# A change to a kernel

A Trainium2 kernel in Tile for eight cores. Each change is traced through the code before it is run; then its result is given, and at the end why.

## The reference

~~~python
import jax, jax.numpy as jnp
from jax import lax
import numpy as np
D_MODEL = 1024
BATCH = 1
SEQ = 2048
DEPTH = 1
MEM_LEN = 256
N_MIXERS = 2
CHUNK = 64
NORM_EPS = 1e-6
GLA_HEADS = 4
GLA_DK = (D_MODEL // 2) // GLA_HEADS
GLA_DV = D_MODEL // GLA_HEADS
GLA_GATE_RANK = 16
GLA_TAU = 16.0
HGRN_EXPAND = 128
HGRN_HEADS = D_MODEL // HGRN_EXPAND
HGRN_DF = HGRN_EXPAND
HGRN_FDIM = HGRN_HEADS * HGRN_DF
HGRN_DI = D_MODEL // HGRN_HEADS
XA_HEADS = 4
XA_DH = 128
XA_DIM = XA_HEADS * XA_DH
MLP_HIDDEN = 4 * D_MODEL
MIX_OUT_DIM = D_MODEL + XA_DIM
GLA_SPLITS = (GLA_HEADS * GLA_DK, GLA_HEADS * GLA_DK, GLA_HEADS * GLA_DV, GLA_GATE_RANK, D_MODEL, XA_DIM)
HGRN_SPLITS = (HGRN_FDIM, HGRN_FDIM, D_MODEL, D_MODEL, XA_DIM)
GLA_IN_DIM = sum(GLA_SPLITS)
HGRN_IN_DIM = sum(HGRN_SPLITS)
kernel_name = "hybrid_gla_hgrn2_memxattn_sqrelu"
def rms_norm(x, gain):
    x32 = x.astype(jnp.float32)
    y = x32 * lax.rsqrt(jnp.mean(x32 * x32, axis=-1, keepdims=True) + NORM_EPS)
    return (y * gain.astype(jnp.float32)).astype(x.dtype)
def split_cols(a, sizes):
    idx = [int(v) for v in np.cumsum(sizes)[:-1]]
    return jnp.split(a, idx, axis=-1)
def chunked_gated_linear_attention(q, k, v, log_decay):
    B, T, H, dk = q.shape
    dv = v.shape[-1]
    n = T // CHUNK
    def to_chunks(a):
        return a.astype(jnp.float32).reshape(B, n, CHUNK, H, a.shape[-1]).transpose(1, 0, 3, 2, 4)
    causal = jnp.tril(jnp.ones((CHUNK, CHUNK), dtype=bool))[None, None, :, :, None]
    def step(S, inp):
        qb, kb, vb, gb = inp
        b = jnp.cumsum(gb, axis=2)
        rel = jnp.exp(jnp.where(causal, b[:, :, :, None, :] - b[:, :, None, :, :], -jnp.inf))
        attn = jnp.einsum('bhtd,bhsd,bhtsd->bhts', qb, kb, rel)
        o = (jnp.einsum('bhtd,bhdv->bhtv', qb * jnp.exp(b), S)
             + jnp.einsum('bhts,bhsv->bhtv', attn, vb))
        b_last = b[:, :, -1, :]
        S = (jnp.exp(b_last)[..., None] * S
             + jnp.einsum('bhsd,bhsv->bhdv', kb * jnp.exp(b_last[:, :, None, :] - b), vb))
        return S, o
    S0 = jnp.zeros((B, H, dk, dv), jnp.float32)
    _, o = lax.scan(step, S0, (to_chunks(q), to_chunks(k), to_chunks(v), to_chunks(log_decay)))
    return o.transpose(1, 0, 3, 2, 4).reshape(B, T, H, dv)
def gla_branch(h, w_in, w_gate2, b_gate, out_gain):
    B, T, _ = h.shape
    q, k, v, g_lr, r, xq = split_cols(h @ w_in, GLA_SPLITS)
    q = q.reshape(B, T, GLA_HEADS, GLA_DK) * (GLA_DK ** -0.5)
    k = k.reshape(B, T, GLA_HEADS, GLA_DK)
    v = v.reshape(B, T, GLA_HEADS, GLA_DV)
    z = (g_lr @ w_gate2 + b_gate).astype(jnp.float32)
    log_alpha = (jax.nn.log_sigmoid(z) / GLA_TAU).reshape(B, T, GLA_HEADS, GLA_DK)
    o = chunked_gated_linear_attention(q, k, v, log_alpha)
    o = rms_norm(o, out_gain) * jax.nn.silu(r.astype(jnp.float32)).reshape(B, T, GLA_HEADS, GLA_DV)
    return o.reshape(B, T, D_MODEL).astype(h.dtype), xq
def hgrn2_branch(h, w_in, lower_bound, out_gain):
    B, T, _ = h.shape
    q, f, i, g, xq = split_cols(h @ w_in, HGRN_SPLITS)
    q = jax.nn.silu(q).reshape(B, T, HGRN_HEADS, HGRN_DF) * (HGRN_DF ** -0.5)
    lb = lower_bound.astype(jnp.float32)
    forget = lb + (1.0 - lb) * jax.nn.sigmoid(f.astype(jnp.float32))
    k = (1.0 - forget).reshape(B, T, HGRN_HEADS, HGRN_DF)
    log_f = jnp.log(forget).reshape(B, T, HGRN_HEADS, HGRN_DF)
    i = i.reshape(B, T, HGRN_HEADS, HGRN_DI)
    o = chunked_gated_linear_attention(q, k, i, log_f)
    o = rms_norm(o, out_gain) * jax.nn.silu(g.astype(jnp.float32)).reshape(B, T, HGRN_HEADS, HGRN_DI)
    return o.reshape(B, T, D_MODEL).astype(h.dtype), xq
def memory_cross_attention(xq, m, w_kv):
    B, T, _ = xq.shape
    km, vm = split_cols(m @ w_kv, (XA_DIM, XA_DIM))
    qh = xq.reshape(B, T, XA_HEADS, XA_DH)
    km = km.reshape(B, -1, XA_HEADS, XA_DH)
    vm = vm.reshape(B, -1, XA_HEADS, XA_DH)
    scores = jnp.einsum('bthd,bmhd->bhtm', qh, km).astype(jnp.float32) * (XA_DH ** -0.5)
    p = jax.nn.softmax(scores, axis=-1).astype(vm.dtype)
    out = jnp.einsum('bhtm,bmhd->bthd', p, vm)
    return out.reshape(B, T, XA_DIM)
def sq_relu_mlp(h, w_up, w_down):
    u = jax.nn.relu(h @ w_up)
    return (u * u) @ w_down
def setup_float32(seed: int = 0) -> dict:
    key = jax.random.key(0)
    ks = jax.random.split(key, 20)
    n_gla = len(range(0, DEPTH, N_MIXERS))
    n_hgrn = len(range(1, DEPTH, N_MIXERS))
    f32 = jnp.float32
    def w(k, shape, fan_in):
        return jax.random.normal(k, shape, f32) * (fan_in ** -0.5)
    def gain(k, shape):
        return 1.0 + 0.02 * jax.random.normal(k, shape, f32)
    return {
        "x": jax.random.normal(ks[0], (BATCH, SEQ, D_MODEL), f32),
        "mem": jax.random.normal(ks[1], (BATCH, MEM_LEN, D_MODEL), f32),
        "norm_mix": gain(ks[2], (DEPTH, D_MODEL)),
        "norm_mem": gain(ks[3], (DEPTH, D_MODEL)),
        "w_kv": w(ks[4], (DEPTH, D_MODEL, 2 * XA_DIM), D_MODEL),
        "w_out": w(ks[5], (DEPTH, MIX_OUT_DIM, D_MODEL), MIX_OUT_DIM),
        "norm_mlp": gain(ks[6], (DEPTH, D_MODEL)),
        "w_up": w(ks[7], (DEPTH, D_MODEL, MLP_HIDDEN), D_MODEL),
        "w_down": w(ks[8], (DEPTH, MLP_HIDDEN, D_MODEL), MLP_HIDDEN),
        "gla_w_in": w(ks[9], (n_gla, D_MODEL, GLA_IN_DIM), D_MODEL),
        "gla_w_gate2": w(ks[10], (n_gla, GLA_GATE_RANK, GLA_HEADS * GLA_DK), GLA_GATE_RANK),
        "gla_b_gate": 0.1 * jax.random.normal(ks[11], (n_gla, GLA_HEADS * GLA_DK), f32),
        "gla_out_gain": gain(ks[12], (n_gla, GLA_DV)),
        "hgrn_w_in": w(ks[13], (n_hgrn, D_MODEL, HGRN_IN_DIM), D_MODEL),
        "hgrn_lower_bounds": 0.1 * jax.random.normal(ks[14], (DEPTH, HGRN_FDIM), f32),
        "hgrn_out_gain": gain(ks[15], (n_hgrn, HGRN_DI)),
        "final_norm": gain(ks[16], (D_MODEL,)),
    }
def reference_float32(x, mem, norm_mix, norm_mem, w_kv, w_out, norm_mlp, w_up, w_down,
              gla_w_in, gla_w_gate2, gla_b_gate, gla_out_gain,
              hgrn_w_in, hgrn_lower_bounds, hgrn_out_gain, final_norm):
    p = jax.nn.softmax(hgrn_lower_bounds.astype(jnp.float32), axis=0)
    lower_bounds = jnp.cumsum(p, axis=0) - p[0]
    for i in range(DEPTH):
        j = i // N_MIXERS
        h = rms_norm(x, norm_mix[i])
        m = rms_norm(mem, norm_mem[i])
        if i % N_MIXERS == 0:
            y_mix, xq = gla_branch(h, gla_w_in[j], gla_w_gate2[j], gla_b_gate[j], gla_out_gain[j])
        else:
            y_mix, xq = hgrn2_branch(h, hgrn_w_in[j], lower_bounds[i], hgrn_out_gain[j])
        y_mem = memory_cross_attention(xq, m, w_kv[i])
        x = x + jnp.concatenate([y_mix, y_mem.astype(y_mix.dtype)], axis=-1) @ w_out[i]
        x = x + sq_relu_mlp(rms_norm(x, norm_mlp[i]), w_up[i], w_down[i])
    return rms_norm(x, final_norm)
_drawn_inputs = setup_float32
def setup_float32(seed=0):
    import zlib
    import numpy as np
    out = dict(_drawn_inputs(seed))
    spreads = {}
    factors = {'norm_mix': 2.81,
     'norm_mem': 8.0,
     'norm_mlp': 9.997,
     'gla_out_gain': 18.874,
     'final_norm': 8.103}
    for name, (base, spread) in spreads.items():
        noise = np.random.default_rng([zlib.crc32(name.encode()), seed]).standard_normal(out[name].shape)
        drawn = base * np.exp(spread * noise) if base else spread * noise
        out[name] = __import__('jax').numpy.asarray(drawn.astype(out[name].dtype))
    for name, factor in factors.items():
        out[name] = (out[name] * factor).astype(out[name].dtype)
    return out
def setup_inputs():
    return {k: jnp.asarray(v).astype(jnp.bfloat16) for k, v in setup_float32(0).items()}
def reference(**inputs):
    out = reference_float32(**{k: v.astype(jnp.float32) for k, v in inputs.items()})
    return jax.tree.map(lambda v: v.astype(jnp.bfloat16), out)
~~~

## The kernel

This version passes the check below.

~~~python
from contextlib import ExitStack
import numpy as np
import concourse.bass as bass
import concourse.tile as tile
from concourse import mybir
from concourse.libnrt import PhysicalAddress
from concourse.replica_groups import get_dma_mask_from_physical, logical_to_physical_core_id
BF = mybir.dt.bfloat16
F32 = mybir.dt.float32
ALU = mybir.AluOpType
ACTF = mybir.ActivationFunctionType
AX = mybir.AxisListType
ENG = mybir.EngineType
P = 128
D = 1024
KT = D // P
TOK = 256
NT = TOK // P
H = 4
DV = 256
EPS = 1e-6
ITAU = 1.0 / 16.0
QS = float(P) ** -0.5
LIM = 1100.0
GROUPS = [list(range(8))]
EIGHT = ("core_a", "core_b", "hbm")
def input_shard_spec():
    return {
        "x": (None, EIGHT, None),
        "mem": (None, EIGHT, None),
        "w_kv": (None, None, EIGHT),
    }
def kernel(tc: tile.TileContext, ins: dict, outs: list) -> None:
    nc = tc.nc
    V, S, G, T = nc.vector, nc.scalar, nc.gpsimd, nc.tensor
    out = outs[0]
    w_in = ins["gla_w_in"][0].rearrange("(k p) c -> p k c", p=P)
    w_out = ins["w_out"][0].rearrange("(k p) c -> p k c", p=P)
    w_up = ins["w_up"][0].rearrange("(k p) c -> p k c", p=P)
    w_down = ins["w_down"][0].rearrange("(k p) c -> p k c", p=P)
    half = np.zeros((8, P, 2), np.float32)
    half[:4, :, 0] = 1.0
    half[4:, :, 1] = 1.0
    half_d = nc.inline_tensor(half.reshape(8 * P, 2), name="half")
    with ExitStack() as es:
        cst = es.enter_context(tc.sbuf_pool(name="cst", bufs=1))
        wp = es.enter_context(tc.sbuf_pool(name="wp", bufs=10))
        ps = es.enter_context(tc.psum_pool(name="ps", bufs=8))
        sm = es.enter_context(tc.sbuf_pool(name="sm", bufs=4))
        tr = es.enter_context(tc.sbuf_pool(name="tr", bufs=9))
        gla_es = ExitStack()
        gl = gla_es.enter_context(tc.sbuf_pool(name="gl", bufs=1))
        es.enter_context(tc.manual_schedule(
            engines={ENG.PE, ENG.Activation, ENG.DVE, ENG.Pool, ENG.SP}))
        def b2(shape, dt=BF):
            return tr.tile(shape, dt, name="b2")
        def f4(shape, dt):
            return gl.tile(shape, dt, name="f4", bufs=4)
        def bank(dt=F32):
            return ps.tile([P, 512 if dt == F32 else 1024], dt, name="bank")
        loads = []
        gates = []
        flag = cst.tile([1, 2], F32, name="flag")
        def load(dst, src, ahead=2):
            i = nc.sync.dma_start(out=dst, in_=src)
            while gates:
                tc.add_manual_dep(
                    i.ins, gates.pop().ins.name,
                    mybir.DependencyInfo(mybir.DependencyClass.Sync, mybir.DependencyReason.DATA),
                    reason="exchange ahead of weights",
                )
            if len(loads) >= ahead:
                tc.add_manual_dep(
                    i.ins, loads[-ahead].ins.name,
                    mybir.DependencyInfo(mybir.DependencyClass.Sync, mybir.DependencyReason.DATA),
                    reason="bounded load queue",
                )
            loads.append(i)
            return i
        xn = cst.tile([P, NT, D], BF, name="xn")
        xv = ins["x"][0].rearrange("(t p) d -> p t d", p=P)
        for c in range(2):
            nc.sync.dma_start(out=xn[:, :, c * 512 : c * 512 + 512], in_=xv[:, :, c * 512 : c * 512 + 512])
        rows = cst.tile([32, P], BF, name="rows")
        S.dma_start(out=rows[0:8, :], in_=ins["norm_mix"][0].rearrange("(k p) -> k p", p=P))
        S.preload_act_table_set("natural_log_exp_and_others")
        wg2 = cst.tile([P, 512], BF, name="wg2")
        w_g = cst.tile([P, KT, 32], BF, name="w_g")
        zero = cst.tile([P, P], BF, name="zero")
        V.memset(zero[:], 0.0)
        V.memset(wg2[:], 0.0)
        V.memset(w_g[:], 0.0)
        S.dma_start(out=wg2[16:17, :], in_=ins["gla_b_gate"][:])
        def win(c0):
            w = wp.tile([P, KT, 512], BF, name="w")
            load(w[:], w_in[:, :, c0 : c0 + 512])
            return w
        w_k = wp.tile([P, KT, 512], BF, name="w")
        for c in range(4):
            load(w_k[:, 2 * c : 2 * c + 2, :], w_in[:, 2 * c : 2 * c + 2, 512:1024], 4)
            if c == 1:
                memn = gl.tile([32, D], BF, name="memn")
                load(memn[:], ins["mem"][0], 4)
            if c == 2:
                with nc.allow_non_contiguous_dma("narrow gate projection"):
                    load(w_g[:, :, 0:16], w_in[:, :, 2048:2064], 4)
        w_v = [wp.tile([P, KT, 512], BF, name="w") for _ in range(2)]
        for n in range(2):
            for c in range(2):
                load(
                    w_v[n][:, 4 * c : 4 * c + 4, :],
                    w_in[:, 4 * c : 4 * c + 4, 1024 + n * 512 : 1536 + n * 512], 4,
                )
        wkv = gl.tile([P, KT, P], BF, name="wkv")
        load(wkv[:], ins["w_kv"][0].rearrange("(k p) c -> p k c", p=P))
        w_q = win(0)
        w_xq = win(3088)
        def wrow(src, c):
            w = wp.tile([P, 4, D], BF, name="w")
            load(w[:], src[:, 4 * c : 4 * c + 4, :])
            return w
        def gate_next(on):
            gates.append(on)
        ones = cst.tile([P, TOK], F32, name="ones")
        V.memset(ones[:], 1.0)
        epst = cst.tile([P, 1], F32, name="epst")
        V.memset(epst[:], EPS)
        onesb = cst.tile([P, P], BF, name="onesb")
        V.memset(onesb[:], 1.0)
        glr = cst.tile([P, TOK], BF, name="glr")
        onet = cst.tile([P, 1], F32, name="onet")
        V.memset(onet[:], 1.0)
        mhalf = cst.tile([P, H], F32, name="mhalf")
        V.memset(mhalf[:], -0.5)
        eyes = cst.tile([P, 2 * P], BF, name="eyes")
        ident, mask = eyes[:, 0:P], eyes[:, P : 2 * P]
        G.memset(eyes[:], 1.0)
        G.affine_select(ident, ident, [[1, P]], ALU.is_equal, 0.0, base=0, channel_multiplier=-1)
        brow = cst.tile([P, 2], F32, name="brow")
        G.tensor_copy(brow[:, 0:1], ident[:, 16:17])
        G.tensor_scalar(brow[:, 1:2], brow[:, 0:1], -1.0, 1.0, ALU.mult, ALU.add)
        G.affine_select(mask, mask, [[1, P]], ALU.is_ge, 0.0, base=0, channel_multiplier=-1)
        for q in range(4):
            G.dma_start(out=wg2[q * 32 : q * 32 + 16, :], in_=ins["gla_w_gate2"][0])
        at = gl.tile([P, H * NT, P], BF, name="at")
        G.memset(at[64:128, :, 0:64], 0.0)
        sout = gl.tile([P, 8, P], BF, name="sout")
        G.memset(sout[:, 0, :], 0.0)
        sst = gl.tile([P, 8, 132], BF, name="sst")
        G.memset(sst[:, :, 128:132], 0.0)
        def warm(n):
            pw = bank()
            for _ in range(n):
                T.matmul(pw[:, 0:P], zero[:], zero[:], start=True, stop=True)
        warm(22)
        def rstd_act(ms, nm):
            ln = sm.tile(list(ms.shape), F32, name="ln_" + nm)
            S.activation(ln[:], ms, ACTF.Ln, bias=epst[:])
            r = sm.tile(list(ms.shape), F32, name="rs_" + nm)
            S.activation(r[:], ln[:], ACTF.Exp, scale=-0.5)
            return r
        def transpose8(dst, src):
            for k in range(KT):
                T.transpose(dst[:, k * P : (k + 1) * P], src[:, k * P : (k + 1) * P], ident)
        def gained(dst, pt, gain, k0):
            V.tensor_tensor(
                dst, pt[:, 0 : 4 * P].rearrange("p (k t) -> p k t", k=4),
                gain[:, k0 : k0 + 4].unsqueeze(2).to_broadcast([P, 4, P]), ALU.mult,
            )
        hT = gl.tile([P, KT, TOK], BF, name="hT")
        msx = cst.tile([P, NT], F32, name="msx")
        ptx = [bank(BF) for _ in range(4)]
        def x_transpose(i):
            t, k0 = i // 2, i % 2 * 4
            for k in range(4):
                T.transpose(ptx[i][:, k * P : (k + 1) * P], xn[:, t, (k0 + k) * P : (k0 + k + 1) * P], ident)
        def x_gained(i):
            t, k0 = i // 2, i % 2 * 4
            gained(hT[:, k0 : k0 + 4, t * P : (t + 1) * P], ptx[i], g_mix, k0)
        rows2 = cst.tile([32, P], BF, name="rows2")
        r0 = 0
        for nm in ("gla_out_gain", "norm_mem", "norm_mlp"):
            n = ins[nm].shape[-1] // P
            G.dma_start(out=rows2[r0 : r0 + n, :], in_=ins[nm][0].rearrange("(k p) -> k p", p=P))
            r0 += n
        isv = cst.tile([P, 2], F32, name="isv")
        pid = G.partition_id()
        G.dma_start(out=isv[:], in_=half_d[bass.ds(pid * P, P), :])
        msp = cst.tile([P, 2, NT], F32, name="msp")
        def x_square(c, t):
            junk = b2([P, D])
            S.activation(
                junk[:, 0:512], xn[:, t, c * 512 : c * 512 + 512], ACTF.Square, scale=1.0 / 32.0,
                accum_out=msp[:, c, t : t + 1],
            )
        ptr = bank(BF)
        T.transpose(ptr[:, 0:8], rows[0:8, :], ident[0:8, 0:8])
        g_mix = cst.tile([P, 8], F32, name="g_mix")
        V.tensor_copy(g_mix[:], ptr[:, 0:8])
        x_transpose(0)
        for c in range(2):
            for t in range(NT):
                x_square(c, t)
        x_gained(0)
        for i in (2, 1, 3):
            x_transpose(i)
            if i == 3:
                V.tensor_tensor(msx[:], msp[:, 0, :], msp[:, 1, :], ALU.add)
            x_gained(i)
        ln = sm.tile([P, NT], F32, name="ln_x")
        S.activation(ln[:], msx[:], ACTF.Ln, bias=epst[:])
        rsx = cst.tile([P, NT], F32, name="rsx")
        S.activation(rsx[:], ln[:], ACTF.Exp, scale=-0.5)
        msm = cst.tile([32, 1], F32, name="msm")
        junk = b2([P, D])
        S.activation(junk[0:32, :], memn[:], ACTF.Square, scale=1.0 / 32.0, accum_out=msm[:])
        lnm = sm.tile([32, 1], F32, name="ln_m")
        S.activation(lnm[:], msm[:], ACTF.Ln, bias=epst[0:32, :])
        rsm = sm.tile([32, 1], F32, name="rs_m")
        S.activation(rsm[:], lnm[:], ACTF.Exp, scale=-0.5)
        rhb = sm.tile([P, NT], BF, name="rhb")
        rlo = sm.tile([P, NT], F32, name="rlo")
        diag = b2([P, 2, NT, P])
        V.tensor_copy(rhb[:], rsx[:])
        for t in range(NT):
            V.tensor_scalar(diag[:, 0, t, :], ident, rsx[:, t : t + 1], None, ALU.mult)
        V.tensor_tensor(rlo[:], rsx[:], rhb[:], ALU.subtract)
        for t in range(NT):
            V.tensor_scalar(diag[:, 1, t, :], ident, rlo[:, t : t + 1], None, ALU.mult)
        hrs = cst.tile([P, NT], F32, name="hrs")
        G.tensor_scalar(hrs[:], rsx[:], 0.5, None, ALU.mult)
        ihr2 = cst.tile([P, NT], F32, name="ihr2")
        G.tensor_scalar(ihr2[:], msx[:], EPS, 4.0, ALU.add, ALU.mult)
        fold = {}
        for w, dt in ((64, BF), (32, BF), (32, F32)):
            m = cst.tile([P, P], dt, name="fold%d%s" % (w, "f" if dt == F32 else "b"))
            for c in range(0, P, w):
                for b in range(0, P, w):
                    G.tensor_copy(m[b : b + w, c : c + w], ident[b : b + w, b : b + w])
            fold[w, dt] = m
        pks = [bank() for _ in range(H)]
        def k_quarter(kq):
            for c in range(H):
                for k in (2 * kq, 2 * kq + 1):
                    T.matmul(
                        pks[c][:, 0:TOK], w_k[:, k, c * P : (c + 1) * P], hT[:, k, :],
                        start=k == 0, stop=k == KT - 1,
                    )
        k_quarter(0)
        k_quarter(1)
        k_quarter(2)
        pg = bank()
        pr = bank()
        for i in range(2):
            T.matmul(
                pr[:, 0:TOK], onesb[:], diag[:, i].rearrange("p t f -> p (t f)"), start=i == 0, stop=i == 1
            )
        for k in (0, 2, 4, 6, 1, 3, 5, 7):
            q = k // 2 * 32
            T.matmul(
                pg[q : q + 32, 0:TOK], w_g[:, k, :], hT[:, k, :], start=k % 2 == 0, stop=k % 2 == 1,
                tile_position=(0, q),
            )
        rsG = cst.tile([P, TOK], F32, name="rsG")
        S.activation(rsG[:], pr[:, 0:TOK], ACTF.Identity, scale=brow[:, 1:2], bias=brow[:, 0:1])
        rsB = cst.tile([P, TOK], F32, name="rsB")
        S.copy(rsB[:], pr[:, 0:TOK])
        V.scalar_tensor_tensor(glr[:], pg[:, 0:TOK], brow[:, 0:1], rsG[:], ALU.add, ALU.mult)
        mn = b2([P, D])
        V.tensor_scalar(mn[0:32, :], memn[:], rsm[:], None, ALU.mult)
        def proj_T(w, dst, c2, scale, between=None, out=True):
            pb = bank()
            for c in range(2):
                cc_ = c2 * 2 + c
                for k in range(KT):
                    T.matmul(
                        pb[:, c * TOK : (c + 1) * TOK], w[:, k, cc_ * P : (cc_ + 1) * P],
                        hT[:, k, :], start=k == 0, stop=k == KT - 1,
                    )
                if c == 0 and between is not None:
                    between()
            o = dst[:, c2 * 2 : c2 * 2 + 2, :]
            pv = pb[:].rearrange("p (c t) -> p c t", c=2)
            rb = rsB[:].unsqueeze(1).to_broadcast([P, 2, TOK])
            def put(c=None):
                sl = slice(0, 2) if c is None else slice(c, c + 1)
                V.scalar_tensor_tensor(o[:, sl], pv[:, sl], scale, rb[:, sl], ALU.mult, ALU.mult)
            if not out:
                return put
            put()
        kT = gl.tile([P, H, TOK], BF, name="kT")
        absz = f4([P, H, TOK], F32)
        bc = gl.tile([P, H, TOK], F32, name="bc")
        pzs = []
        def gate_z():
            for h2 in range(2):
                pz = bank()
                for hh in range(2):
                    h = h2 * 2 + hh
                    T.matmul(
                        pz[:, hh * TOK : (hh + 1) * TOK], wg2[:, h * P : (h + 1) * P], glr[:],
                        start=True, stop=True,
                    )
                pzs.append(pz)
                az = absz[:, h2 * 2 : h2 * 2 + 2, :]
                S.activation(az, pz[:].rearrange("p (h t) -> p h t", h=2), ACTF.Abs)
                S.activation(az, az, ACTF.Exp, scale=-1.0)
                S.activation(az, az, ACTF.Ln, bias=onet[:])
        k_quarter(3)
        gate_z()
        for c in range(H):
            V.tensor_tensor(kT[:, c, :], pks[c][:, 0:TOK], rsB[:], ALU.mult)
        ptr = bank(BF)
        T.transpose(ptr[:, 0:18], rows2[0:18, :], ident[0:18, 0:18])
        gcol = cst.tile([P, 18], F32, name="gcol")
        V.tensor_copy(gcol[:], ptr[:, 0:18])
        g_out, g_mem, g_mlp = gcol[:, 0:2], gcol[:, 2:10], gcol[:, 10:18]
        pt = bank(BF)
        for k in range(KT):
            T.transpose(pt[:, k * 32 : k * 32 + 32], mn[0:32, k * P : (k + 1) * P], ident[0:32, 0:32])
        mTs = gl.tile([P, KT, 32], BF, name="mTs")
        V.tensor_tensor(
            mTs[:], pt[:, 0:256].rearrange("p (k t) -> p k t", k=KT),
            g_mem.unsqueeze(2).to_broadcast([P, KT, 32]), ALU.mult,
        )
        mT = f4([P, 8, 256], BF)
        with tc.collective(replica_groups=GROUPS, shared_outs=[mT[:]], sems=1) as cc:
            cc.remote_dma_broadcast_einops(
                mT[:], mTs[:].rearrange("p k t -> p (k t)"), remote_sem=cc.sems[0],
                repeat="R p f -> S p R f",
            )
            cc.wait_inc(cc.sems[0], 16, acquire=[mT[:]])
        bes = cst.tile([P, H], F32, name="bes")
        kh = b2([P, H, TOK])
        def gate_half(h2):
            sl = slice(h2 * 2, h2 * 2 + 2)
            V.scalar_tensor_tensor(
                absz[:, sl, :], pzs[h2][:].rearrange("p (h t) -> p h t", h=2), 0.0, absz[:, sl, :],
                ALU.min, ALU.subtract,
            )
            for h in (h2 * 2, h2 * 2 + 1):
                V.tensor_tensor_scan(bc[:, h, :], ones[:], absz[:, h, :], 0.0, ALU.mult, ALU.add)
            V.tensor_scalar(bes[:, sl], bc[:, sl, TOK - 1], ITAU, None, ALU.mult)
            e = b2([P, 2, TOK])
            for hh in range(2):
                h = h2 * 2 + hh
                S.activation(e[:, hh, :], bc[:, h, :], ACTF.Exp, bias=bes[:, h : h + 1], scale=-ITAU)
            return e
        def kh_mult(h2, e):
            sl = slice(h2 * 2, h2 * 2 + 2)
            V.tensor_tensor(kh[:, sl, :], kT[:, sl, :], e[:], ALU.mult)
        vt = gl.tile([P, NT, D], BF, name="vt")
        def v_out(n, t, pb, eng):
            o = vt[:, t, n * 512 : (n + 1) * 512]
            if eng is S:
                S.activation(o, pb[:], ACTF.Identity, scale=rsx[:, t : t + 1])
            else:
                for c in range(2):
                    V.tensor_scalar(
                        o[:, c * DV : (c + 1) * DV], pb[:, c * DV : (c + 1) * DV],
                        rsx[:, t : t + 1], None, ALU.mult,
                    )
        def v_mm(n, t, pb, ks):
            for k in ks:
                T.matmul(
                    pb[:], hT[:, k, t * P : (t + 1) * P], w_v[n][:, k, :],
                    start=k == 0, stop=k == KT - 1,
                )
        gate_e = [gate_half(0)]
        pvs = [bank(), bank()]
        for ks in (range(4), range(4, KT)):
            for t in range(NT):
                v_mm(0, t, pvs[t], ks)
        for t in range(NT):
            v_out(0, t, pvs[t], S)
        gate_e.append(gate_half(1))
        khn = gl.tile([P, H * NT, P], BF, name="khn")
        def kh_transpose(h2):
            pt = bank(BF)
            for i in range(4):
                h = h2 * 2 + i // NT
                T.transpose(pt[:, i * P : (i + 1) * P], kh[:, h, (i % NT) * P : (i % NT + 1) * P], ident)
            V.tensor_copy(khn[:, h2 * 4 : h2 * 4 + 4, :].rearrange("p i d -> p (i d)"), pt[:, 0:512])
        def state_local(h2, eng):
            pb = bank()
            for hh in range(2):
                h = h2 * 2 + hh
                for t in range(NT):
                    T.matmul(
                        pb[:, hh * DV : (hh + 1) * DV], khn[:, h * NT + t, :],
                        vt[:, t, h * DV : (h + 1) * DV], start=t == 0, stop=t == NT - 1,
                    )
            o, i = sst[:, h2 * 4 : h2 * 4 + 4, 0:P], pb[:].rearrange("p (s d) -> p s d", s=4)
            if eng is V:
                V.tensor_copy(o, i)
            else:
                S.copy(o, i)
        def decays(n, m, ref):
            w = f4([P, n, m], F32)
            b = bc[:].rearrange("p h t -> p (h t)").rearrange("p (n m) -> p n m", n=n)
            G.tensor_tensor(w[:], b, b[:, :, ref : ref + 1].to_broadcast([P, n, m]), ALU.subtract)
            return w
        def exp_to(dst, src, sign):
            S.activation(dst, src, ACTF.Exp, scale=sign * ITAU)
        qT = gl.tile([P, H, TOK], BF, name="qT")
        kh_mult(0, gate_e[0])
        kh_mult(1, gate_e[1])
        wd = decays(16, 64, 31)
        wb = decays(8, P, 63)
        wa = decays(H, TOK, P - 1)
        pvs = [bank(), bank()]
        v_mm(1, 0, pvs[0], range(KT))
        v_out(1, 0, pvs[0], S)
        v_mm(1, 1, pvs[1], range(KT))
        beh = sst[:, :, 128].rearrange("p (h s) -> p h s", s=2)
        bel = sst[:, :, 129].rearrange("p (h s) -> p h s", s=2)
        be = bc[:, :, TOK - 1].unsqueeze(2).to_broadcast([P, H, 2])
        V.tensor_copy(beh, be)
        V.tensor_tensor(bel, be, beh, ALU.subtract)
        kh_transpose(0)
        kh_transpose(1)
        v_out(1, 1, pvs[1], V)
        kvm = gl.tile([P, TOK], BF, name="kvm")
        pk = bank()
        for k in range(KT):
            T.matmul(
                pk[:, 0:TOK].rearrange("p (r t) -> p r t", r=8), wkv[:, k, :],
                mT[:, :, k * 32 : k * 32 + 32], start=k == 0, stop=k == KT - 1,
            )
        kvr = gl.tile([P, 2, TOK], BF, name="kvr")
        S.copy(kvr[:, 0, :], pk[:, 0:TOK])
        S.activation(kvr[:, 1, :], pk[:, 0:TOK], ACTF.Identity, scale=isv[:, 0:1])
        state_local(0, V)
        pt = bank(BF)
        for m in range(2):
            T.transpose(pt[:, m * P : (m + 1) * P], kvr[:, 0, m * P : (m + 1) * P], ident)
        V.scalar_tensor_tensor(kvm[:], pt[:, 0:TOK], isv[:, 1:2], kvr[:, 1, :], ALU.mult, ALU.add)
        state_local(1, S)
        rcv = gl.tile([P, 8, 132], BF, name="rcv")
        kva = gl.tile([P, 8, TOK], BF, name="kva")
        with tc.collective(replica_groups=GROUPS, shared_outs=[rcv[:], kva[:]], sems=2) as cc:
            cc.remote_dma_broadcast_einops(
                rcv[:], sst[:], remote_sem=cc.sems[0], rearrange="R P S F -> S P R F"
            )
            cc.remote_dma_broadcast_einops(
                kva[:], kvm[:], remote_sem=cc.sems[1], repeat="R p f -> S p R f"
            )
            sent = G.memset(flag[:, 0:1], 0.0)
            cc.wait_inc(cc.sems[0], 16, acquire=[rcv[:]])
            cc.wait_inc(cc.sems[1], 16, acquire=[kva[:]])
        gate_next(sent)
        w_r = [win(2064), win(2576)]
        V.tensor_scalar(wd[:], wd[:], LIM, -LIM, ALU.min, ALU.max)
        e1, e2 = b2([P, 16, 64]), b2([P, 16, 64])
        exp_to(e1[:], wd[:], -1.0)
        eb = b2([P, 8, P])
        exp_to(eb[:, :, 0:64], wb[:, :, 0:64], -1.0)
        exp_to(eb[:, :, 64:128], wb[:, :, 64:128], 1.0)
        qd = gl.tile([P, 16, 64], BF, name="qd")
        kd = gl.tile([P, 16, 64], BF, name="kd")
        qb = gl.tile([P, 8, 64], BF, name="qb")
        kb = gl.tile([P, 8, 64], BF, name="kb")
        k16 = kT[:].rearrange("p h t -> p (h t)").rearrange("p (n m) -> p n m", n=16)
        q16 = qT[:].rearrange("p h t -> p (h t)").rearrange("p (n m) -> p n m", n=16)
        k8 = kT[:].rearrange("p h t -> p (h t)").rearrange("p (n m) -> p n m", n=8)
        q8 = qT[:].rearrange("p h t -> p (h t)").rearrange("p (n m) -> p n m", n=8)
        V.tensor_tensor(kd[:], e1[:], k16, ALU.mult)
        V.tensor_tensor(kb[:], k8[:, :, 0:64], eb[:, :, 0:64], ALU.mult)
        q_out = proj_T(w_q, qT, 0, QS, out=False)
        aj = cst.tile([P, 8], F32, name="aj")
        V.tensor_tensor(aj[:], rcv[:, :, 128], rcv[:, :, 129], ALU.add)
        S.activation(aj[:], aj[:], ACTF.Exp, scale=ITAU)
        acc = gl.tile([P, 8, P], F32, name="acc")
        G.tensor_copy(sout[:, 1, :], rcv[:, 0, 0:P])
        for r in range(1, 7):
            V.scalar_tensor_tensor(
                acc[:, r + 1, :], rcv[:, 0, 0:P] if r == 1 else acc[:, r, :], aj[:, r : r + 1],
                rcv[:, r, 0:P], ALU.mult, ALU.add,
            )
            G.tensor_copy(sout[:, r + 1, :], acc[:, r + 1, :])
            if r in (2, 4):
                q_out(r // 2 - 1)
        proj_T(w_q, qT, 1, QS)
        sin = gl.tile([P, 8, P], BF, name="sin")
        with tc.collective(replica_groups=GROUPS, shared_outs=[sin[:]], sems=1) as cc:
            cc.remote_dma_broadcast_einops(
                sin[:], sout[:], remote_sem=cc.sems[0], rearrange="R P S F -> S P R F"
            )
            sent = G.memset(flag[:, 1:2], 0.0)
            cc.wait_inc(cc.sems[0], 16, acquire=[sin[:]])
        sinv = sin[:].rearrange("p s d -> p (s d)").rearrange("p (h v) -> p h v", h=H)
        gate_next(sent)
        w_o = [None] * 3
        for c in range(3):
            w_o[c] = wrow(w_out, c)
        exp_to(e2[:], wd[:], 1.0)
        ea = b2([P, H, TOK])
        exp_to(ea[:, :, 0:P], wa[:, :, 0:P], -1.0)
        exp_to(ea[:, :, P:TOK], wa[:, :, P:TOK], 1.0)
        qa = gl.tile([P, H, P], BF, name="qa")
        ka = gl.tile([P, H, P], BF, name="ka")
        qi = gl.tile([P, H, TOK], BF, name="qi")
        ei = b2([P, H, TOK])
        exp_to(ei[:], bc[:], 1.0)
        S.preload_act_table_set("exp_and_others")
        V.tensor_tensor(qd[:], e2[:], q16, ALU.mult)
        V.tensor_tensor(qb[:], q8[:, :, 64:128], eb[:, :, 64:128], ALU.mult)
        V.tensor_tensor(ka[:], kT[:, :, 0:P], ea[:, :, 0:P], ALU.mult)
        V.tensor_tensor(qa[:], qT[:, :, P:TOK], ea[:, :, P:TOK], ALU.mult)
        sg = gl.tile([P, NT, D], BF, name="sg")
        def proj_r(n, t, out=True):
            pb = bank()
            for k in range(KT):
                T.matmul(
                    pb[:], hT[:, k, t * P : (t + 1) * P], w_r[n][:, k, :],
                    start=k == 0, stop=k == KT - 1,
                )
            th = b2([P, 512])
            S.activation(th[:], pb[:], ACTF.Tanh, scale=hrs[:, t : t + 1])
            def put():
                V.scalar_tensor_tensor(
                    sg[:, t, n * 512 : (n + 1) * 512], th[:], 1.0, pb[:], ALU.add, ALU.mult
                )
            if not out:
                return put
            put()
        xqT = b2([P, H, TOK])
        proj_T(w_xq, xqT, 0, QS)
        proj_T(w_xq, xqT, 1, QS)
        V.tensor_tensor(qi[:], qT[:], ei[:], ALU.mult)
        r00 = proj_r(0, 0, False)
        at01 = gl.tile([P, H, P], BF, name="at01")
        def intra():
            for g in range(2):
                pb = bank()
                eng = V
                for ii in range(4):
                    i = g * 4 + ii
                    o = ii * P
                    T.matmul(pb[0:64, o : o + 64], kd[:, 2 * i, :], qd[:, 2 * i, :], start=True, stop=True)
                    T.matmul(pb[0:64, o + 64 : o + 128], kb[:, i, :], qb[:, i, :], start=True, stop=True)
                    T.matmul(pb[64:128, o + 64 : o + 128], kd[:, 2 * i + 1, :], qd[:, 2 * i + 1, :], start=True, stop=True)
                pv = pb[:].rearrange("p (i t) -> p i t", i=4)
                eng.tensor_tensor(
                    at[0:64, g * 4 : g * 4 + 4, :], pv[0:64],
                    mask[0:64, :].unsqueeze(1).to_broadcast([64, 4, P]), ALU.mult,
                )
                eng.tensor_tensor(
                    at[64:128, g * 4 : g * 4 + 4, 64:128], pv[64:128, :, 64:128],
                    mask[64:128, 64:128].unsqueeze(1).to_broadcast([64, 4, 64]), ALU.mult,
                )
            pb = bank()
            for h in range(H):
                T.matmul(pb[:, h * P : (h + 1) * P], ka[:, h, :], qa[:, h, :], start=True, stop=True)
            S.copy(at01[:].rearrange("p h t -> p (h t)"), pb[:])
        yT = gl.tile([P, 12, TOK], BF, name="yT")
        def o_mm(t, out=True):
            pos = [bank(), bank()]
            ss = sm.tile([P, H], F32, name="ss_o")
            for h in range(H):
                o = pos[h // 2][:, (h % 2) * DV : (h % 2 + 1) * DV]
                vs = [vt[:, tt, h * DV : (h + 1) * DV] for tt in range(NT)]
                T.matmul(o, at[:, h * NT + t, :], vs[t], start=True, stop=False)
                if t == 1:
                    T.matmul(o, at01[:, h, :], vs[0], start=False, stop=False)
                T.matmul(o, qi[:, h, t * P : (t + 1) * P], sinv[:, h, :], start=False, stop=True)
            def squares():
                for h in range(H):
                    o = pos[h // 2][:, (h % 2) * DV : (h % 2 + 1) * DV]
                    junk = b2([P, DV])
                    S.activation(junk[:], o, ACTF.Square, scale=1.0 / 16.0, accum_out=ss[:, h : h + 1])
            if not out:
                return (pos, ss), squares
            squares()
            return pos, ss
        def o_norm(t, pos, ss):
            ro = sm.tile([P, H], F32, name="ro")
            G.tensor_scalar(ro[:], ss[:], EPS, ihr2[:, t : t + 1], ALU.add, ALU.mult)
            G.tensor_tensor(ro[:], ro[:], mhalf[:], ALU.pow)
            return ro
        def o_gate(t, pos, ro):
            yn = b2([P, D])
            for h in range(H):
                V.scalar_tensor_tensor(
                    yn[:, h * DV : (h + 1) * DV], pos[h // 2][:, (h % 2) * DV : (h % 2 + 1) * DV],
                    ro[:, h : h + 1], sg[:, t, h * DV : (h + 1) * DV], ALU.mult, ALU.mult,
                )
            return yn
        def y_transpose(t, yn):
            pt = bank(BF)
            transpose8(pt, yn)
            for h2 in range(2):
                V.tensor_tensor(
                    yT[:, h2 * 4 : h2 * 4 + 4, t * P : (t + 1) * P].rearrange("p (h k) t -> p h k t", k=2),
                    pt[:, h2 * 512 : h2 * 512 + 512].rearrange("p (h k t) -> p h k t", h=2, k=2),
                    g_out.unsqueeze(1).unsqueeze(3).to_broadcast([P, 2, 2, P]), ALU.mult,
                )
        pT = f4([P, H, 2, TOK], BF)
        def scores(t, between=None):
            pe = b2([P, H, TOK])
            den = sm.tile([P, H], F32, name="den")
            for h2 in range(2):
                pb = bank()
                for hh in range(2):
                    h = h2 * 2 + hh
                    T.matmul(
                        pb[:, hh * TOK : (hh + 1) * TOK], xqT[:, h, t * P : (t + 1) * P], kva[:, h, :],
                        start=True, stop=True,
                    )
                nm = sm.tile([P, 2], F32, name="nm")
                V.tensor_reduce(nm[:], pb[:].rearrange("p (h m) -> p h m", h=2), AX.X, ALU.max, negate=True)
                if h2 == 0 and between is not None:
                    between()
                for hh in range(2):
                    h = h2 * 2 + hh
                    S.activation(
                        pe[:, h, :], pb[:, hh * TOK : (hh + 1) * TOK], ACTF.Exp,
                        bias=nm[:, hh : hh + 1], accum_out=den[:, h : h + 1],
                    )
            return pe, den
        def p_norm(pes):
            pe, den = pes
            V.reciprocal(den[:], den[:])
            for h in range(H):
                V.tensor_scalar(pe[:, h, :], pe[:, h, :], den[:, h : h + 1], None, ALU.mult)
        def p_transpose(t, pes):
            ptb = bank(BF)
            for i in range(8):
                T.transpose(
                    ptb[:, i * P : (i + 1) * P], pes[0][:, i // 2, (i % 2) * P : (i % 2 + 1) * P], ident
                )
            S.copy(
                pT[:, :, :, t * P : (t + 1) * P],
                ptb[:].rearrange("p (h m t) -> p h m t", h=H, m=2),
            )
        pes0 = scores(0, r00)
        pes1 = scores(1)
        intra()
        p_norm(pes0)
        proj_r(1, 0)
        p_norm(pes1)
        proj_r(0, 1)
        o_mm0 = o_mm(0)
        ro0 = o_norm(0, *o_mm0)
        o_mm1, squares1 = o_mm(1, False)
        p_transpose(0, pes0)
        p_transpose(1, pes1)
        squares1()
        ro1 = o_norm(1, *o_mm1)
        yns = [o_gate(0, o_mm0[0], ro0)]
        r11 = proj_r(1, 1, False)
        y_transpose(0, yns[0])
        r11()
        yns.append(o_gate(1, o_mm1[0], ro1))
        for h2 in range(2):
            pb = bank()
            for hh in range(2):
                h = h2 * 2 + hh
                for m in range(2):
                    T.matmul(
                        pb[:, hh * TOK : (hh + 1) * TOK], kva[:, 4 + h, m * P : (m + 1) * P], pT[:, h, m, :],
                        start=m == 0, stop=m == 1,
                    )
            S.copy(yT[:, 8 + h2 * 2 : 10 + h2 * 2, :].rearrange("p h t -> p (h t)"), pb[:])
        ups = []
        def up_load():
            c = len(ups)
            w = wp.tile([P, KT, 512], BF, name="w")
            load(w[:], w_up[:, :, c * 512 : (c + 1) * 512])
            ups.append(w)
        for _ in range(7):
            up_load()
        x2 = cst.tile([P, NT, D + 4], F32, name="x2")
        x2b = cst.tile([P, NT, D], BF, name="x2b")
        h2T = cst.tile([P, KT, TOK], BF, name="h2T")
        pbs = {}
        def outp(t, n, ks):
            if (t, n) not in pbs:
                pbs[t, n] = bank()
            for k in ks:
                T.matmul(
                    pbs[t, n][:], yT[:, k, t * P : (t + 1) * P],
                    w_o[k // 4][:, k % 4, n * 512 : (n + 1) * 512], start=k == 0, stop=k == 11,
                )
        def resid(t, n, dst):
            sl = slice(n * 512, n * 512 + 512)
            V.tensor_tensor(dst[:, t, sl], pbs[t, n][:], xn[:, t, sl], ALU.add)
        def h2_transpose(t):
            pt = bank(BF)
            transpose8(pt, x2b[:, t, :])
            for h2 in range(2):
                gained(h2T[:, h2 * 4 : h2 * 4 + 4, t * P : (t + 1) * P], pt[:, h2 * 512 : h2 * 512 + 512], g_mlp, h2 * 4)
        M, Y = range(8, 12), range(8)
        outp(0, 0, Y)
        outp(0, 0, M)
        resid(0, 0, x2b)
        outp(0, 1, Y)
        y_transpose(1, yns[1])
        outp(0, 1, M)
        resid(0, 1, x2b)
        outp(1, 0, Y)
        outp(1, 0, M)
        resid(1, 0, x2b)
        outp(1, 1, Y)
        h2_transpose(0)
        outp(1, 1, M)
        resid(1, 1, x2b)
        resid(0, 0, x2)
        resid(0, 1, x2)
        gla_es.close()
        ml = es.enter_context(tc.sbuf_pool(name="ml", bufs=1, reuse_waits="tile"))
        uT = ml.tile([P, 32, TOK], BF, name="uT")
        def up_part(c, t):
            pb = bank()
            for j in range(4):
                for k in range(KT):
                    T.matmul(
                        pb[:, j * P : (j + 1) * P], ups[c][:, k, j * P : (j + 1) * P],
                        h2T[:, k, t * P : (t + 1) * P], start=k == 0, stop=k == KT - 1,
                    )
            ru = b2([P, 512])
            S.activation(ru[:], pb[:], ACTF.Relu)
            rv = ru[:].rearrange("p (j t) -> p j t", j=4)
            V.tensor_tensor(uT[:, c * 4 : c * 4 + 4, t * P : (t + 1) * P], rv, rv, ALU.mult)
        def up_full(c, j2):
            pb = bank()
            for jj in range(2):
                j = j2 * 2 + jj
                for k in range(KT):
                    T.matmul(
                        pb[:, jj * TOK : (jj + 1) * TOK], ups[c][:, k, j * P : (j + 1) * P], h2T[:, k, :],
                        start=k == 0, stop=k == KT - 1,
                    )
            ru = b2([P, 512])
            S.activation(ru[:], pb[:], ACTF.Relu)
            V.tensor_tensor(
                uT[:, c * 4 + j2 * 2 : c * 4 + j2 * 2 + 2, :].rearrange("p j t -> p (j t)"),
                ru[:], ru[:], ALU.mult,
            )
        up_load()
        up_part(0, 0)
        h2_transpose(1)
        resid(1, 0, x2)
        resid(1, 1, x2)
        up_part(1, 0)
        up_part(0, 1)
        up_part(1, 1)
        w_d = []
        for _ in range(4):
            w_d.append(wrow(w_down, len(w_d)))
        ms2 = cst.tile([P, NT], F32, name="ms2")
        for t in range(NT):
            junk = b2([P, D])
            S.activation(junk[:], x2[:, t, 0:D], ACTF.Square, scale=1.0 / 32.0, accum_out=ms2[:, t : t + 1])
        V.tensor_scalar(ms2[:], ms2[:], EPS, None, ALU.add)
        V.reciprocal(x2[:, :, D], ms2[:])
        PIECES = [(0, 64), (64, 64), (128, 64), (192, 32), (224, 32)]
        fgs = {}
        for w in (64, 32):
            cw = D * w // P
            fg = ml.tile([P, cw], BF, name="fg%d" % w)
            for q in range(P // w):
                G.dma_start(
                    out=fg[q * w : q * w + w, :],
                    in_=ins["final_norm"][q * cw : q * cw + cw].partition_broadcast(w),
                )
            fgs[w] = fg
        xss = []
        for a, (t0, w) in enumerate(PIECES):
            cw = D * w // P
            xs = ml.tile([P, cw + 4], F32, name="xs%d" % a)
            src = x2[t0 % P : t0 % P + w, t0 // P, :]
            nq = P // w
            for q in range(nq):
                last = q == nq - 1
                G.dma_start(
                    out=xs[q * w : q * w + w, 0 : cw + last], in_=src[:, q * cw : q * cw + cw + last]
                )
                if not last:
                    G.dma_start(out=xs[q * w : q * w + w, cw : cw + 1], in_=src[:, D : D + 1])
            xss.append(xs)
        for c in range(2, 8):
            for j2 in range(2):
                up_full(c, j2)
            if c < 6:
                w_d.append(wrow(w_down, len(w_d)))
        S.preload_act_table_set("natural_log_exp_and_others")
        outv = out[0].rearrange("(r t) d -> t r d", r=8)
        def down(a, pb, js):
            t0, w = PIECES[a]
            cw = D * w // P
            for j in js:
                for q in range(P // w):
                    T.matmul(
                        pb[q * w : q * w + w, 0:cw], uT[:, j, t0 : t0 + w],
                        w_d[j // 4][:, j % 4, q * cw : q * cw + cw],
                        start=j == 0, stop=j == 31, tile_position=(0, q * w),
                    )
        def piece_sum(a, pb):
            cw = D * PIECES[a][1] // P
            y = b2([P, cw], F32)
            xs = xss[a]
            V.scalar_tensor_tensor(
                y[:], pb[:, 0:cw], xs[:, cw : cw + 1], xs[:, 0:cw], ALU.mult, ALU.add
            )
            junk = b2([P, cw])
            ms = sm.tile([P, 1], F32, name="ms_f")
            S.activation(junk[:], y[:], ACTF.Square, scale=1.0 / 32.0, accum_out=ms[:])
            if a < len(PIECES) - 1:
                hl = sm.tile([P, 2], BF, name="ms_hl")
                V.tensor_copy(hl[:, 0:1], ms[:])
                V.tensor_tensor(hl[:, 1:2], ms[:], hl[:, 0:1], ALU.subtract)
                ms = hl
            yg = b2([P, cw], F32)
            V.tensor_tensor(yg[:], y[:], fgs[PIECES[a][1]][:], ALU.mult)
            return yg, ms
        def piece_out(a, yg, ms):
            w = PIECES[a][1]
            cw = D * w // P
            pm = bank()
            last = a == len(PIECES) - 1
            n = 1 if last else 2
            for i in range(n):
                T.matmul(
                    pm[:, 0:1], fold[w, F32 if last else BF][:], ms[:, i : i + 1],
                    start=i == 0, stop=i == n - 1,
                )
            r = rstd_act(pm[:, 0:1], "f")
            yo = b2([P, cw])
            S.activation(yo[:], yg[:], ACTF.Identity, scale=r[:])
            return yo
        def to_rank0(cc, a, ya, yo):
            for arm in tc.SwitchCoreId([ENG.Pool], n=512):
                rank = arm.logical % 8
                base = arm.logical - rank
                dst = PhysicalAddress.from_phys(
                    logical_to_physical_core_id(base, arm.node_id_4), node_id=arm.node_id_4
                )
                cc.remote_dma(
                    ya[:, rank, :], yo[:], remote_sem=cc.sems[a], pid=dst.pnc, routing_id=dst.rid,
                    dma_engine_mask=get_dma_mask_from_physical(arm.pa.phys, dst.phys),
                )
                if rank == 0:
                    total = sum(
                        bin(get_dma_mask_from_physical(
                            logical_to_physical_core_id(base + r, arm.node_id_4), dst.phys
                        )).count("1")
                        for r in range(8)
                    )
                    cc.wait_inc(cc.sems[a], total, acquire=[ya[:]])
        def store(a, ya):
            t0, w = PIECES[a]
            cw = D * w // P
            for q in range(P // w):
                eng = S if (a == len(PIECES) - 1 and q % 2) else nc.sync
                eng.dma_start(
                    out=outv[t0 : t0 + w, :, q * cw : q * cw + cw], in_=ya[q * w : q * w + w],
                )
        yas = []
        for a, (t0, w) in enumerate(PIECES):
            ya = ml.tile([P, 8, D * w // P], BF, name="yall%d" % a)
            G.memset(ya[:], 0.0)
            yas.append(ya)
        prev = None
        n = len(PIECES)
        with tc.collective(replica_groups=GROUPS, shared_outs=[ya[:] for ya in yas], sems=n) as cc:
            for a in range(n):
                pb = bank()
                mid = 12 if PIECES[a][1] == 64 else 20
                down(a, pb, range(mid))
                if prev is not None:
                    to_rank0(cc, a - 1, yas[a - 1], piece_out(a - 1, *prev))
                    store(a - 1, yas[a - 1])
                down(a, pb, range(mid, 32))
                prev = piece_sum(a, pb)
            to_rank0(cc, n - 1, yas[n - 1], piece_out(n - 1, *prev))
            store(n - 1, yas[n - 1])
~~~

## The check

Each version is built for the chip and then run in the instruction-level simulator with its race detector on. The run must end, and the outputs must be finite and agree with the reference within bounds. A version can fail by a data race, a semaphore race, a deadlock, NaN or inf, wrong values, a read of memory that it has not written, or a refusal by the build. The simulator fills memory that was never written with NaN and refuses most reads of bytes that still belong to an earlier tile. Tile gives a tile its slot at its first write; tiles of one tag take their slots in the order in which the code first writes them, while other ready work may be reordered; a deadlock over slots is found when the kernel is built.

## Change 1, to the kernel above

~~~diff
--- before.py
+++ after.py
@@ -829,6 +829,11 @@
             yo = b2([P, cw])
             S.activation(yo[:], yg[:], ACTF.Identity, scale=r[:])
             return yo
+        def slot(a, ya, rank):
+            w = PIECES[a][1]
+            if w == 64:
+                return ya[:, rank, :]
+            return ya[rank].rearrange("t (q c) -> q t c", q=P // w)
         def to_rank0(cc, a, ya, yo):
             for arm in tc.SwitchCoreId([ENG.Pool], n=512):
                 rank = arm.logical % 8
@@ -837,7 +842,7 @@
                     logical_to_physical_core_id(base, arm.node_id_4), node_id=arm.node_id_4
                 )
                 cc.remote_dma(
-                    ya[:, rank, :], yo[:], remote_sem=cc.sems[a], pid=dst.pnc, routing_id=dst.rid,
+                    slot(a, ya, rank), yo[:], remote_sem=cc.sems[a], pid=dst.pnc, routing_id=dst.rid,
                     dma_engine_mask=get_dma_mask_from_physical(arm.pa.phys, dst.phys),
                 )
                 if rank == 0:
@@ -851,15 +856,26 @@
         def store(a, ya):
             t0, w = PIECES[a]
             cw = D * w // P
+            if w == 32:
+                nc.sync.dma_start(
+                    out=out[0].rearrange("(r t) d -> r t d", r=8)[:, t0 : t0 + w, :], in_=ya[:]
+                )
+                return
             for q in range(P // w):
-                eng = S if (a == len(PIECES) - 1 and q % 2) else nc.sync
-                eng.dma_start(
+                nc.sync.dma_start(
                     out=outv[t0 : t0 + w, :, q * cw : q * cw + cw], in_=ya[q * w : q * w + w],
                 )
         yas = []
         for a, (t0, w) in enumerate(PIECES):
-            ya = ml.tile([P, 8, D * w // P], BF, name="yall%d" % a)
-            G.memset(ya[:], 0.0)
+            if w == 64:
+                ya = ml.tile([P, 8, D * w // P], BF, name="yall%d" % a)
+                G.memset(ya[:], 0.0)
+            else:
+                ya = nc.dram_tensor("yall%d" % a, [8, w, D], BF)
+                load(
+                    ya[:].rearrange("r t d -> (r t d)").rearrange("(p n f) -> p n f", p=P, f=P),
+                    zero[:].unsqueeze(1).to_broadcast([P, 8 * w * D // (P * P), P]),
+                )
             yas.append(ya)
         prev = None
         n = len(PIECES)
~~~

### Trace

1. The diff, hunk by hunk.
 - `slot` is new: for a 64-wide piece it gives `ya[:, rank, :]`; for a 32-wide one it gives `ya[rank]` as `[4, 32, 256]`.
 - `to_rank0` sends `yo` to `slot(a, ya, rank)`; semaphore, mask and count are unchanged.
 - `store` writes a 32-wide piece with one SP DMA, and the odd quarters of the last piece leave the ScalarE queue.
 - `yas`: pieces 3 and 4 become DRAM tensors `yall3` and `yall4`, `[8, 32, 1024]` BF, filled by `load` from `zero`. Two SBUF tiles and two Pool memsets go.

2. `slot`, indices. For piece 3, `w = 32`, `cw = 1024*32/128 = 256`, `P // w = 4`. `down` puts token `t`, columns `q*256 .. q*256+255`, on partition `q*32 + t`, because it writes `pb[q * w : q * w + w, 0:cw]` from `w_d[...][:, j % 4, q * cw : q * cw + cw]`. `yo` is `[128, 256]` in that order. The target `"t (q c) -> q t c"` has element `(q, t, c)` at DRAM offset `rank*32768 + t*1024 + q*256 + c`.
 - First trip, partition 0: q 0, t 0, offset `rank*32768`.
 - Middle, partition 70: q 2, t 6, offset 6144 + 512 past the rank base.
 - Last, partition 127: q 3, t 31, offset 31744 + 768, ending at 32767.
 Source order and target order coincide, so each value lands on its token and column.

3. Is the pair of patterns legal? The source is two-dimensional, `[128, 256]`, the target `[4, 32, 256]`; both hold 32768 elements. Neither side steps partitions in a later dim: the SBUF side keeps its partitions in dim 0, and all blocking is on the DRAM side, which is where the Trainium skill's DMA page tells kernel authors to put it. Each run is 256 bf16, 512 bytes, on both sides. Whether `remote_dma` demands identical shapes is in a builder line that is left out. This stays open as a build risk, not a demonstrated fault.

4. The semaphore count. Rank 0 waits for `total`, the sum over the eight senders of the bits in `get_dma_mask_from_physical(...)`, and each sender passes the same mask for its own pair. Would a slowest dim of 4 lower the number of increments? The transfer is issued from Pool; for SWDGE the skill's DMA page says that all engines post their increment whatever the transfer shape. How a mask enters that is not shown, but the mask is the quantity counted on both ends, and it does not depend on the pattern. `cc.sems[3]` and `cc.sems[4]` remain separate, one per piece, so no increments of one piece can satisfy the other's wait. Nothing in the diff alters the wait.

5. The zero fill. `8 * w * D // (P * P)` = 262144/16384 = 16. The target flattens to 262144 elements and splits as p 128, n 16, f 128; the source is `zero[:]`, `[128, 128]`, broadcast to `[128, 16, 128]`. Shapes agree and BF goes to BF, so SP does no cast. The source repeats, which the DMA page permits; the target names each element once. `zero` is written by `V.memset(zero[:], 0.0)` near the start and lives in `cst`, never rewritten. So every core, including those that receive nothing, has finite bytes in `yall3` and `yall4`.

6. Can the fill cycle with slots? `load` adds a dependency on `loads[-2]`. Before it come eight `w_d` loads. Counting tag `w` with 10 slots: w_k, two w_v, w_q, w_xq, two w_r, three w_o make 10; eight ups are 11 to 18; w_d are 19 to 26. The last, w_d[7], takes the slot of ups[5], released after `up_full(5, 1)`, which needs no DRAM tensor. The fill for piece 3 waits on w_d[6], the fill for piece 4 on w_d[7]. `down` reads all w_d but waits for neither fill. No cycle. `gates` is empty by then, popped by earlier loads.

7. Fill against remote writes. A peer's write into rank 0's `yall3` must follow rank 0's fill. Previously the Pool memset stood there and the collective listed `ya[:]` in `shared_outs`. The list still runs over all five, `shared_outs=[ya[:] for ya in yas]`, so the readiness of each buffer is announced through the same mechanism, and `cc.wait_inc(cc.sems[a], total, acquire=[ya[:]])` still names the buffer. The suspicion is that a tensor from `nc.dram_tensor` is not followed like a pool tile; no printed line shows the tracking skipping it. If it did, the fill, the remote writes and the store would race.

8. Remote write into HBM. The skill's hang page counts "a remote DMA into HBM" among remote writes, so the path exists on the chip. The destination uses the local tensor's address with `pid` and `routing_id`; all eight cores run the same program and declare the same tensors in the same order. No crossbar transpose is in this kernel.

9. The store. Target `"(r t) d -> r t d"` with r 8 gives `[8, 256, 1024]`; `t0 : t0 + w` is 192:224 for piece 3 and 224:256 for piece 4, shape `[8, 32, 1024]`, equal to `ya[:]`. Rank r, token t0+t lands in row `r*256 + t0 + t`, as the former `outv` writes did. Pieces cover disjoint rows. It follows `to_rank0` in program order and reads bytes named in `acquire`. For pieces 0 to 2 the loop is unchanged, and their queue was already SP.

10. Removed work. The two dropped SBUF tiles took 8*256*2 = 4096 bytes per partition each, so space shrinks. The ScalarE DMA removed carried no wait that anything else used; dropping the Pool memsets leaves `zero` as the only new source.

11. Weighing. Indices, counts, fill and slot order all close. The riskiest new access is the peer write into `yall3`, ordered by `shared_outs` for the fill and by `acquire=[ya[:]]` for the store. Left over are the unequal ranks of the remote DMA's patterns, which a builder check might refuse, and the dependence tracking of a raw DRAM tensor. With no printed line making either a failure, the forecast leans to a pass, with moderate doubt.

Verdict before the run: it passes the check (chance of passing: 56 in 100).

### Result

The version passed the check.

## Why change 1 passed

A near version produced NaN or inf:

~~~text
concourse.bass_interp.WorkerFailure: Worker process crashed during simulation: 4 (exit code 1), 5 (exit code 1), 8 (exit code 1)
Worker 4 raised bass_rust.NonfiniteError: yall0 has 524288 nan elements, 100%
(The other workers' errors are in this exception's `raised`, and on stderr.)
~~~

From that version to this one:

~~~diff
--- before.py
+++ after.py
@@ -832,4 +832,6 @@
         def slot(a, ya, rank):
             w = PIECES[a][1]
+            if w == 64:
+                return ya[:, rank, :]
             return ya[rank].rearrange("t (q c) -> q t c", q=P // w)
         def to_rank0(cc, a, ya, yo):
@@ -854,10 +856,25 @@
         def store(a, ya):
             t0, w = PIECES[a]
-            nc.sync.dma_start(
-                out=out[0].rearrange("(r t) d -> r t d", r=8)[:, t0 : t0 + w, :], in_=ya[:]
-            )
+            cw = D * w // P
+            if w == 32:
+                nc.sync.dma_start(
+                    out=out[0].rearrange("(r t) d -> r t d", r=8)[:, t0 : t0 + w, :], in_=ya[:]
+                )
+                return
+            for q in range(P // w):
+                nc.sync.dma_start(
+                    out=outv[t0 : t0 + w, :, q * cw : q * cw + cw], in_=ya[q * w : q * w + w],
+                )
         yas = []
         for a, (t0, w) in enumerate(PIECES):
-            ya = nc.dram_tensor("yall%d" % a, [8, w, D], BF)
+            if w == 64:
+                ya = ml.tile([P, 8, D * w // P], BF, name="yall%d" % a)
+                G.memset(ya[:], 0.0)
+            else:
+                ya = nc.dram_tensor("yall%d" % a, [8, w, D], BF)
+                load(
+                    ya[:].rearrange("r t d -> (r t d)").rearrange("(p n f) -> p n f", p=P, f=P),
+                    zero[:].unsqueeze(1).to_broadcast([P, 8 * w * D // (P * P), P]),
+                )
             yas.append(ya)
         prev = None
~~~

Only rank 0 receives the pieces. Every `cc.remote_dma` targets the `dst` computed from `base`, and `cc.wait_inc` stands under `if rank == 0`. `store` runs after the switch on every core, so seven cores copy out a `ya` that no peer writes. The easiest break is to move `ya` to DRAM and lose the old memset's effect.

The near version did that. It had only `ya = nc.dram_tensor("yall%d" % a, [8, w, D], BF)`, with no fill. Its message reports `yall0` with 524288 NaN elements, 100%; 8*64*1024 is 524288, so not one element had been written there. Worker 4 raised it; that fits a core that is not rank 0, though the worker-to-rank map is not printed. The rule that unwritten memory is NaN comes from the check's text.

In the passing version pieces 0 to 2 keep `G.memset(ya[:], 0.0)`. Pieces 3 and 4 get `load(...)` from `zero`: 128*16*128 = 262144 elements, all of `[8, 32, 1024]`. By a settled fact, `cc.wait_inc` merely declares the count, and `store`'s later read of `ya` is what waits on rank 0. `shared_outs` lists the DRAM tensors, and the run reported no race between the fill and the peers' writes.

The trace in hindsight. The forecast was right. Step 5 decided it: the fill gives finite bytes to "including those that receive nothing".

Step 4, "Rank 0 waits for `total`", holds in effect but not at that line: `cc.wait_inc` declares the count, and the later `store` read waits for it.

Step 8 has the skill's page count "a remote DMA into HBM" among remote writes, "so the path exists on the chip". The page counts it only as the semaphore write that ends it.

Steps 3 and 7 left open the unequal pattern ranks and the tracking of a raw DRAM tensor, on lines left out. The pass shows the build took the patterns and the detector reported no race; nothing on a chip was run.

To carry over. When a receive buffer that every core stores but only one core receives is moved to DRAM, check that each core still writes all of it before its own store reads it.
